# A change to a kernel

A Trainium2 kernel in Tile. Each change is traced through the code before it is run; then its result is given, and at the end why.

## The inputs

From the reference program:

~~~python
D_MODEL = 2048
BATCH = 1
SEQ = 512
DEPTH = 1
MIX_WIDTH = D_MODEL
FOURIER_HEAD_DIM = 128
FOURIER_HEADS = (MIX_WIDTH // 2) // FOURIER_HEAD_DIM
FOURIER_WIDTH = FOURIER_HEADS * FOURIER_HEAD_DIM
GMLP_HEAD_DIM = 128
GMLP_HEADS = (MIX_WIDTH - FOURIER_WIDTH) // GMLP_HEAD_DIM
GMLP_WIDTH = GMLP_HEADS * GMLP_HEAD_DIM
CHUNK = 128
IN_WIDTH = FOURIER_WIDTH + 2 * GMLP_WIDTH
D_FF = (-(-8 * D_MODEL // (3 * 256))) * 256
EPS = 1e-6
kernel_name = "hybrid_fnet_gmlp_encoder_block"
_drawn_inputs = setup_inputs
def setup_inputs(seed: int = 0) -> dict:
    key = jax.random.key(seed)
    ks = jax.random.split(key, 16)
    f32 = jnp.float32
    L = DEPTH
    x = jax.random.normal(ks[0], (BATCH, SEQ, D_MODEL), f32)
    norm_mix = 1.0 + 0.02 * jax.random.normal(ks[1], (L, D_MODEL), f32)
    w_in = jax.random.normal(ks[2], (L, D_MODEL, IN_WIDTH), f32) * D_MODEL ** -0.5
    w_fourier = jax.random.normal(ks[3], (L, FOURIER_HEADS, FOURIER_HEAD_DIM, FOURIER_HEAD_DIM), f32) * FOURIER_HEAD_DIM ** -0.5
    sgu_norm = 1.0 + 0.02 * jax.random.normal(ks[4], (L, GMLP_WIDTH), f32)
    w_spatial = jax.random.normal(ks[5], (L, GMLP_HEADS, CHUNK, CHUNK), f32) * CHUNK ** -0.5
    b_spatial = 1.0 + 0.02 * jax.random.normal(ks[6], (L, GMLP_HEADS, CHUNK), f32)
    w_out = jax.random.normal(ks[7], (L, MIX_WIDTH, D_MODEL), f32) * MIX_WIDTH ** -0.5
    norm_ffn = 1.0 + 0.02 * jax.random.normal(ks[8], (L, D_MODEL), f32)
    w_gate = jax.random.normal(ks[9], (L, D_MODEL, D_FF), f32) * D_MODEL ** -0.5
    w_up = jax.random.normal(ks[10], (L, D_MODEL, D_FF), f32) * D_MODEL ** -0.5
    w_down = jax.random.normal(ks[11], (L, D_FF, D_MODEL), f32) * D_FF ** -0.5
    norm_final = 1.0 + 0.02 * jax.random.normal(ks[12], (D_MODEL,), f32)
    return {"x": x, "norm_mix": norm_mix, "w_in": w_in, "w_fourier": w_fourier,
            "sgu_norm": sgu_norm, "w_spatial": w_spatial, "b_spatial": b_spatial,
            "w_out": w_out, "norm_ffn": norm_ffn, "w_gate": w_gate, "w_up": w_up,
            "w_down": w_down, "norm_final": norm_final}
def setup_inputs(seed=0):
    import zlib
    import numpy as np
    out = dict(_drawn_inputs(seed))
    spreads = {}
    factors = {'norm_mix': 3.354,
     'sgu_norm': 24.09,
     'b_spatial': 22.946,
     'norm_ffn': 13.978,
     'norm_final': 8.474}
    for name, (base, spread) in spreads.items():
        noise = np.random.default_rng([zlib.crc32(name.encode()), seed]).standard_normal(out[name].shape)
        drawn = base * np.exp(spread * noise) if base else spread * noise
        out[name] = __import__('jax').numpy.asarray(drawn.astype(out[name].dtype))
    for name, factor in factors.items():
        out[name] = (out[name] * factor).astype(out[name].dtype)
    return out
~~~

## The kernel

This version passes the check below.

~~~python
import math
from contextlib import ExitStack
import numpy as np
import concourse.bass as bass
import concourse.tile as tile
from concourse import mybir
from concourse._compat import with_exitstack
F32 = mybir.dt.float32
F32R = mybir.dt.float32r
BF16 = mybir.dt.bfloat16
AF = mybir.ActivationFunctionType
ALU = mybir.AluOpType
P = 128
D = 2048
S = 512
KT = D // P
NT = S // P
HEADS = 8
GW = HEADS * P
DFF = 5632
FT = DFF // P
EPS = 1e-6
U = 1024
GATE_AT = 2
WARM = 10
GELU_C = math.sqrt(2.0 / math.pi)
H = S // 2
QUADS = 10
@with_exitstack
def encoder_block(ctx, tc, a, out):
    nc = tc.nc
    mm = nc.tensor.matmul
    ctx.enter_context(tc.manual_schedule(engines={mybir.EngineType.SP}))
    const = ctx.enter_context(tc.tile_pool(name="const", bufs=1))
    wpool = ctx.enter_context(tc.tile_pool(name="w", bufs=3))
    hpool = ctx.enter_context(tc.tile_pool(name="h", bufs=2 * KT))
    spool = ctx.enter_context(tc.tile_pool(name="s", bufs=25))
    small = ctx.enter_context(tc.tile_pool(name="small", bufs=2))
    psum = ctx.enter_context(tc.tile_pool(name="ps", bufs=8, space=bass.MemoryType.PSUM))
    def bank(name):
        return psum.tile([P, S], F32, tag="ps", name=name)
    def slot(name, dtype=F32, shape=(P, U)):
        return spool.tile(list(shape), dtype, tag="s", name=name)
    def htile(name):
        return hpool.tile([P, S], F32R, tag="h", name=name)
    def weights(src, name, pieces=1):
        raw = wpool.tile([P, U], F32, tag="raw", name=f"raw_{name}")
        hi = wpool.tile([P, U], F32R, tag="hi", name=f"hi_{name}")
        lo = wpool.tile([P, U], F32R, tag="lo", name=f"lo_{name}")
        for i in range(pieces):
            c = slice(i * U // pieces, (i + 1) * U // pieces)
            nc.sync.dma_start(raw[:, c], src[:, c])
            if pieces > 1 and i == 0:
                nc.sync.dma_start(xrs[0][:, 1, :], a["xT"][0][:, 1, :])
            nc.scalar.copy(hi[:, c], raw[:, c])
            nc.vector.tensor_sub(lo[:, c], raw[:, c], hi[:, c])
        return hi, lo
    def mm3(ps, lhs, rhs, first, last):
        mm(ps, lhs[0], rhs[0], start=first, stop=False)
        mm(ps, lhs[0], rhs[1], start=False, stop=False)
        mm(ps, lhs[1], rhs[0], start=False, stop=last)
    g_mix = const.tile([P, KT], F32, name="g_mix")
    ones = const.tile([P, P], F32, name="ones")
    nc.vector.memset(ones, 1.0)
    ps = bank("warm")
    for _ in range(WARM):
        mm(ps[:, :P], ones, ones, start=True, stop=True)
    ident = const.tile([P, P], F32, name="ident")
    eps = const.tile([P, 1], F32, name="eps")
    nc.vector.memset(eps, EPS)
    g_sgu = const.tile([P, HEADS], F32, name="g_sgu")
    g_ffn = const.tile([P, KT], F32, name="g_ffn")
    def rsqrt(dst, ssq, scale, shape, name):
        n = shape[1]
        if n == S:
            w, x = slot(f"rsq_{name}", F32, (P, 2, S)), slot(f"rst_{name}", F32, (P, S))
            var, r, t = w[:, 0, :], w[:, 1, :], x
        else:
            w = small.tile([P, 3 * n], F32, tag=f"rsq{n}", name=f"rsq_{name}")
            var, r, t = w[:, :n], w[:, n : 2 * n], w[:, 2 * n :]
        nc.scalar.activation(t, ssq, AF.Sqrt, bias=eps, scale=scale)
        nc.vector.tensor_scalar(var, ssq, scale, EPS, op0=ALU.mult, op1=ALU.add)
        nc.vector.reciprocal(r, t)
        nc.vector.tensor_mul(var, var, r)
        nc.vector.tensor_add(var, var, t)
        nc.vector.reciprocal(r, var)
        nc.vector.tensor_scalar_mul(dst, r, 2.0)
    hT = []
    acc = slot("acc", F32, (P, S))
    xrs = {0: slot("xr0", F32, (P, 2, S))}
    nc.sync.dma_start(xrs[0][:, 0, :], a["xT"][0][:, 0, :])
    nc.sync.dma_start(g_mix, a["norm_mix"])
    def load_h(k):
        if k % 2 == 0 and k:
            xrs[k // 2] = slot(f"xr{k}", F32, (P, 2, S))
            nc.sync.dma_start(xrs[k // 2], a["xT"][k // 2])
        xr = xrs[k // 2][:, k % 2, :]
        hi, lo = htile(f"hhi{k}"), htile(f"hlo{k}")
        g = g_mix[:, k : k + 1]
        nc.scalar.mul(hi, xr, g)
        nc.vector.scalar_tensor_tensor(lo, xr, g, hi, op0=ALU.mult, op1=ALU.subtract)
        hT.append((hi, lo))
        if k == 0:
            nc.scalar.activation(acc, xr, AF.Square)
        else:
            sq = slot(f"sq{k}", F32, (P, S))
            nc.scalar.activation(sq, xr, AF.Square)
            nc.gpsimd.tensor_tensor(out=acc, in0=acc, in1=sq, op=ALU.add)
    def by_token(pss, units, nk, lhs, name, per_k=None, then=()):
        then = dict(then)
        for kk in range(nk // 2):
            hi, lo = weights(units[kk], f"{name}_{kk}", 2 if per_k is not None and kk == 0 else 1)
            for j in range(2):
                k = 2 * kk + j
                if per_k is not None:
                    per_k(k)
                h = lhs(k)
                c = slice(j * S, (j + 1) * S)
                for m in range(NT):
                    t = slice(m * P, (m + 1) * P)
                    mm3(pss[m], (h[0][:, t], h[1][:, t]), (hi[:, c], lo[:, c]), k == 0, k == nk - 1)
            for work in then.get(kk, ()):
                work()
    def by_feature(ps, units, nk, rhs, name):
        per = U // P
        for kk in range(nk // per):
            hi, lo = weights(units[kk], f"{name}_{kk}")
            for j in range(per):
                k = kk * per + j
                c = slice(j * P, (j + 1) * P)
                mm3(ps, (hi[:, c], lo[:, c]), rhs(k), k == 0, k == nk - 1)
    def split(src, dst):
        nc.scalar.copy(dst[0], src)
        nc.vector.tensor_sub(dst[1], src, dst[0])
    def pair(name, width=U):
        if width == U:
            return slot(name + "_hi", F32R), slot(name + "_lo", F32R)
        t = slot(name, F32R, (P, 2, S))
        return t[:, 0, :], t[:, 1, :]
    rstd = const.tile([P, NT], F32, name="rstd")
    rstdB = const.tile([P, S], F32, name="rstdB")
    yf = []
    def fourier_evacuate(pss, n, scaled):
        at = slot(f"a{n}a", F32, (P, 2, S)), slot(f"a{n}b", F32, (P, 2, S))
        av = [at[m // 2][:, m % 2, :] for m in range(NT)]
        for m in range(NT):
            if scaled:
                nc.scalar.mul(av[m], pss[m], rstd[:, m : m + 1])
            elif m % 2:
                nc.scalar.copy(av[m], pss[m])
            else:
                nc.vector.tensor_copy(av[m], pss[m])
        return av
    cls, cs, X = [None, None], [None, None], {}
    def fourier_classes(av, n, scaled):
        if not scaled:
            for m in range(NT):
                nc.vector.tensor_scalar_mul(av[m], av[m], rstd[:, m : m + 1])
        tmp = slot(f"at{n}", F32, (P, 2, S))
        e, o = tmp[:, 0, :], tmp[:, 1, :]
        c = slot(f"ac{n}a", F32, (P, 2, S)), slot(f"ac{n}b", F32, (P, 2, S))
        u, v, y0, y2 = c[0][:, 0, :], c[0][:, 1, :], c[1][:, 0, :], c[1][:, 1, :]
        nc.vector.tensor_sub(u, av[0], av[2])
        nc.vector.tensor_sub(v, av[1], av[3])
        nc.vector.tensor_add(e, av[0], av[2])
        nc.vector.tensor_add(o, av[1], av[3])
        nc.vector.tensor_add(y0, e, o)
        nc.vector.tensor_sub(y2, e, o)
        cls[n] = []
        for i, y in enumerate((u, v, y0, y2)):
            p = pair(f"cls{n}_{i}", S)
            split(y, p)
            cls[n].append(p)
    def both(x, c):
        return x[0][:, c], x[1][:, c]
    def head_columns(h):
        return slice((h % 4) * P, (h % 4 + 1) * P)
    def fourier_tokens(h):
        u, v, y0, y2 = (both(x, head_columns(h)) for x in cls[h // 4])
        ps = bank(f"dft{h}")
        b = ps.rearrange("p (b c) -> p b c", c=P)[:, 0::3, :]
        for i, (st, lo_) in enumerate(((u, 0), (v, 256))):
            mm3(b, st, both(par["tab"], slice(lo_, lo_ + 256)), i == 0, i == 1)
        b = ps.rearrange("p (b c) -> p b c", c=64)[:, 2::3, :]
        mm3(b, y2, both(par["tab"], slice(640, 768)), True, True)
        mm3(ps[:, 192:320], y0, both(par["tab"], slice(512, 640)), True, True)
        X[h] = pair(f"X{h}", S)
        split(ps, X[h])
    def fourier_features(h):
        c = head_columns(h)
        E, O = bank(f"E{h}"), bank(f"O{h}")
        mm3(E[:, :258], both(cs[h // 4][0], c), both(X[h], slice(0, 258)), True, True)
        mm3(O[:, :256], both(cs[h // 4][1], c), both(X[h], slice(256, 512)), True, True)
        w = slot(f"ey{h}", F32, (P, 2, S))
        Es, y = w[:, 0, :], w[:, 1, :]
        nc.scalar.copy(Es[:, :258], E[:, :258])
        for sign, op in ((1, ALU.add), (-1, ALU.subtract)):
            d = y[:, 1::4] if sign > 0 else y[:, 511::-4]
            nc.vector.tensor_tensor(d, Es[:, 0:128], O[:, 128:256], op=op)
            d = y[:, 2:256:4] if sign > 0 else y[:, 510:256:-4]
            nc.vector.tensor_tensor(d, Es[:, 128:192], O[:, 64:128], op=op)
            d = y[:, 4:256:4] if sign > 0 else y[:, 508:256:-4]
            nc.vector.tensor_tensor(d, Es[:, 193:256], O[:, 1:64], op=op)
        nc.vector.tensor_copy(y[:, 0::256], Es[:, 192:257:64])
        Y = pair(f"yf{h}", S)
        split(y, Y)
        yf.append(Y)
    par = {}
    def load_tables():
        par["tab"], par["wf"] = slot("tab"), slot("wf")
        nc.sync.dma_start(par["tab"], a["tables"])
        nc.sync.dma_start(par["wf"], a["w_fourier"])
    def split_tables():
        for k in ("tab", "wf"):
            raw, par[k] = par[k], pair(k + "s")
            split(raw, par[k])
    def fourier_weights(n):
        cs[n] = []
        for i in range(2):
            ps = bank(f"cs{n}_{i}")
            w = both(par["wf"], slice(n * S, (n + 1) * S))
            mm3(ps, both(par["tab"], slice(768 + i * P, 896 + i * P)), w, True, True)
            p = pair(f"csw{n}_{i}", S)
            split(ps, p)
            cs[n].append(p)
    def token_squares():
        ps = bank("ssq")
        for m in range(NT):
            mm(ps[:, m : m + 1], acc[:, m * P : (m + 1) * P], ones[:, 0:1], start=True, stop=True)
        rsqrt(rstd, ps[:, :NT], 1.0 / D, [P, NT], "mix")
    def token_squares_everywhere():
        ps = bank("ssqB")
        mm(ps, ones, acc, start=True, stop=True)
        rsqrt(rstdB, ps, 1.0 / D, [P, S], "mixB")
    def load_small():
        nc.sync.dma_start(ident, a["ident"])
        nc.sync.dma_start(g_sgu, a["sgu_norm"])
        nc.sync.dma_start(g_ffn, a["norm_ffn"])
    def load_spatial():
        par["wsp"], par["bB"] = slot("wsp"), slot("bB")
        nc.gpsimd.dma_start(par["wsp"], a["w_spatial"])
        nc.gpsimd.dma_start(par["bB"], a["b_spatial"].partition_broadcast(P))
    def split_spatial():
        raw, par["wsp"] = par["wsp"], pair("wsps")
        split(raw, par["wsp"])
    pss = [bank(f"a0_{m}") for m in range(NT)]
    by_token(pss, a["w_a"][0], KT, lambda k: hT[k], "a0", load_h, {5: [load_tables], 6: [load_small]})
    av0 = fourier_evacuate(pss, 0, False)
    pss = [bank(f"a1_{m}") for m in range(NT)]
    by_token(
        pss,
        a["w_a"][1],
        KT,
        lambda k: hT[k],
        "a1",
        then={
            1: [token_squares, split_tables],
            3: [lambda: fourier_classes(av0, 0, False)],
            5: [lambda: fourier_weights(0)],
            6: [lambda: fourier_weights(1)],
        },
    )
    av1 = fourier_evacuate(pss, 1, True)
    fourier_classes(av1, 1, True)
    def gelu2(z, s, dst):
        nc.vector.tensor_scalar(s, s, GELU_C * 0.044715, GELU_C, op0=ALU.mult, op1=ALU.add)
        nc.gpsimd.tensor_tensor(out=s, in0=s, in1=z, op=ALU.mult)
        nc.scalar.activation(s, s, AF.Tanh)
        nc.vector.scalar_tensor_tensor(dst, s, 1.0, z, op0=ALU.add, op1=ALU.mult)
    v2 = [slot(f"v2_{m}") for m in range(NT)]
    vss = const.tile([P, NT, 2], F32, name="vss")
    def tokens(h):
        return lambda: fourier_tokens(h)
    def features(h):
        return lambda: fourier_features(h)
    thens = (
        {0: [tokens(0)], **{h: [tokens(h), features(h - 1)] for h in range(1, HEADS)}},
        {0: [features(HEADS - 1)], 3: [token_squares_everywhere], 4: [load_spatial], 6: [split_spatial]},
    )
    for n in range(2):
        pss = [bank(f"v{n}_{m}") for m in range(NT)]
        by_token(pss, a["w_v"][n], KT, lambda k: hT[k], f"v{n}", then=thens[n])
        for m in range(NT):
            t = slot(f"vt{n}_{m}", F32, (P, 2, S))
            z, s = t[:, 0, :], t[:, 1, :]
            nc.scalar.mul(z, pss[m], rstd[:, m : m + 1])
            nc.scalar.activation(s, z, AF.Square)
            d = v2[m][:, n * S : (n + 1) * S]
            gelu2(z, s, d)
            nc.scalar.activation(s, d, AF.Square, accum_out=vss[:, m, n : n + 1])
    vsum = const.tile([P, NT], F32, name="vsum")
    nc.vector.tensor_add(vsum, vss[:, :, 0], vss[:, :, 1])
    vr = const.tile([P, NT], F32, name="vr")
    rsqrt(vr, vsum, 0.25 / GW, [P, NT], "sgu")
    nc.vector.tensor_scalar_mul(vr, vr, 0.5)
    vn = []
    for m in range(NT):
        hi, lo = pair(f"vn{m}")
        nc.scalar.mul(hi, v2[m], vr[:, m : m + 1])
        nc.vector.scalar_tensor_tensor(lo, v2[m], vr[:, m : m + 1], hi, op0=ALU.mult, op1=ALU.subtract)
        vn.append((hi, lo))
    sv = [t.rearrange("p (a b) -> p a b", b=S) for t in v2]
    def spatial(h):
        ps = bank(f"sv{h}")
        c = slice(h * P, (h + 1) * P)
        for n in range(NT):
            mm3(ps[:, n * P : (n + 1) * P], both(vn[n], c), both(par["wsp"], c), True, True)
        b = par["bB"][:, c].unsqueeze(1).to_broadcast([P, NT, P])
        nc.vector.scalar_tensor_tensor(
            sv[h // 2][:, h % 2, :].rearrange("p (n c) -> p n c", c=P),
            ps.rearrange("p (n c) -> p n c", c=P),
            g_sgu[:, h : h + 1],
            b,
            op0=ALU.mult,
            op1=ALU.add,
        )
    yg = []
    us = []
    def gate(h):
        z = us[h]
        nc.vector.scalar_tensor_tensor(z, z, 0.5, sv[h // 2][:, h % 2, :], op0=ALU.mult, op1=ALU.mult)
        Y = pair(f"yg{h}", S)
        split(z, Y)
        yg.append(Y)
    for h in range(HEADS):
        ps = bank(f"u{h}")
        by_feature(ps, a["w_u"][h], KT, lambda k: hT[k], f"u{h}")
        t = slot(f"ut{h}", F32, (P, 2, S))
        z, s = t[:, 0, :], t[:, 1, :]
        nc.vector.tensor_mul(z, ps, rstdB)
        nc.scalar.activation(s, z, AF.Square)
        gelu2(z, s, z)
        us.append(z)
        if h == GATE_AT:
            for i in range(HEADS):
                spatial(i)
            for i in range(h):
                gate(i)
        if h >= GATE_AT:
            gate(h)
    mix = yf + yg
    x2 = [[slot(f"x2_{m}_{i}") for i in range(2)] for m in range(NT)]
    def load_x(i):
        for m in range(NT):
            nc.sync.dma_start(x2[m][i], a["x"][m * P : (m + 1) * P, i * U : (i + 1) * U])
    def x2c(m, n):
        return x2[m][n // 2][:, (n % 2) * S : (n % 2 + 1) * S]
    xss = const.tile([P, NT, 4], F32, name="xss")
    h2 = []
    def transposes(n):
        for i in range(4):
            c = 4 * n + i
            ps = bank(f"xt{c}")
            for m in range(NT):
                nc.tensor.transpose(ps[:, m * P : (m + 1) * P], x2c(m, n)[:, i * P : (i + 1) * P], ident)
            hi, lo = htile(f"h2hi{c}"), htile(f"h2lo{c}")
            g = g_ffn[:, c : c + 1]
            nc.scalar.mul(hi, ps, g)
            nc.vector.scalar_tensor_tensor(lo, ps, g, hi, op0=ALU.mult, op1=ALU.subtract)
            h2.append((hi, lo))
    def squares(m, n, dst):
        j = small.tile([P, S], BF16, tag="sq", bufs=1, name=f"xsq{m}_{n}")
        nc.scalar.activation(j, x2c(m, n), AF.Square, accum_out=dst)
    for n in range(4):
        pss = [bank(f"o{n}_{m}") for m in range(NT)]
        by_token(pss, a["w_out"][n], KT, lambda k: mix[k], f"o{n}", then={4: [lambda: load_x(n)]} if n < 2 else {})
        for m in range(NT):
            nc.vector.tensor_add(x2c(m, n), pss[m], x2c(m, n))
            squares(m, n, xss[:, m, n : n + 1])
        transposes(n)
    xs = const.tile([P, NT], F32, name="xs")
    nc.vector.tensor_reduce(xs, xss, axis=mybir.AxisListType.X, op=ALU.add)
    rstd2 = const.tile([P, NT], F32, name="rstd2")
    rsqrt(rstd2, xs, 1.0 / D, [P, NT], "ffn")
    rg = rstdB
    def ffn_scales():
        ps = bank("rstd2B")
        for m in range(NT):
            dg = small.tile([P, P], F32, tag="dg", name=f"dg{m}")
            nc.vector.tensor_scalar_mul(dg, ident, rstd2[:, m : m + 1])
            mm(ps[:, m * P : (m + 1) * P], ones, dg, start=True, stop=True)
        nc.vector.tensor_copy(rg, ps)
    fss = const.tile([P, NT, 4], F32, name="fss")
    act = [None] * FT
    class Item:
        load = prep = run = out = late = staticmethod(lambda: None)
        def split_weights(self, raw, name):
            self.hi = wpool.tile([P, U], F32R, tag="hi", name=f"hi_{name}")
            self.lo = wpool.tile([P, U], F32R, tag="lo", name=f"lo_{name}")
            split(raw, (self.hi, self.lo))
    class RawUnit(Item):
        def __init__(self, src, name):
            self.src, self.name = src, name
        def load(self):
            self.raw = wpool.tile([P, U], F32, tag="raw", name=f"raw_{self.name}")
            nc.sync.dma_start(self.raw, self.src)
        def prep(self):
            self.split_weights(self.raw, self.name)
    pgu = {}
    acts = {}
    class GateUp(RawUnit):
        def __init__(self, f, up, kk):
            self.f, self.up, self.kk = f, up, kk
            super().__init__(a["w_up" if up else "w_gate"][f][kk], f"{'up' if up else 'g'}{f}_{kk}")
        def run(self):
            f, per = self.f, U // P
            if self.kk == 0:
                pgu[self.up] = bank(f"{'up' if self.up else 'g'}{f}")
            for j in range(per):
                k = self.kk * per + j
                c = slice(j * P, (j + 1) * P)
                mm3(pgu[self.up], (self.hi[:, c], self.lo[:, c]), h2[k], k == 0, k == KT - 1)
        def out(self):
            if self.kk == 0:
                return
            f = self.f
            if not self.up:
                if f == 0:
                    ffn_scales()
                if f % 2 == 0:
                    acts[f // 2] = slot(f"act{f // 2}", F32, (P, 2, S))
                self.z = acts[f // 2][:, f % 2, :]
                self.s = small.tile([P, S], F32, tag="act", bufs=1, name=f"s{f}")
                nc.vector.tensor_mul(self.z, pgu[0], rg)
                nc.scalar.activation(self.s, self.z, AF.Tanh, scale=0.5)
                pgu["gate"] = self
            else:
                s, z = pgu["gate"].s, pgu["gate"].z
                nc.vector.scalar_tensor_tensor(s, pgu[1], 0.5, rg, op0=ALU.mult, op1=ALU.mult)
                nc.vector.tensor_mul(z, z, s)
        def late(self):
            if self.kk and not self.up:
                nc.vector.scalar_tensor_tensor(self.z, self.s, 1.0, self.z, op0=ALU.add, op1=ALU.mult)
    ORDER = (1, 2, 5, 6, 3, 7, 4)
    usum = [slot(f"u{np_}", F32, (P, 2, S)) for np_ in range(2)]
    for np_ in range(2):
        nc.gpsimd.memset(usum[np_], 0.0)
    def out_block(k, t, np_):
        return x2c(2 * (k // 10 - 1) + t, 2 * np_ + k % 10 - 1)
    PRODUCTS = {}
    class Product(Item):
        def __init__(self, q, np_, i):
            self.q, self.np_, self.i, self.name = q, np_, i, f"{q}_{np_}_{i}"
        def load(self):
            k = {1: 11, 2: 21, 5: 12, 6: 22}.get(self.i)
            if k:
                r = PRODUCTS.setdefault((self.q, self.np_), {})
                r[k] = slot(f"w{k}_{self.q}_{self.np_}")
                nc.sync.dma_start(r[k], a["w_down"][2 * self.q + k // 10 - 1][2 * self.np_ + k % 10 - 1])
        def prep(self):
            i, r = self.i, PRODUCTS[self.q, self.np_]
            A1, A2 = acts[2 * self.q], acts[2 * self.q + 1]
            A11, A21, A12, A22 = A1[:, :, :H], A1[:, :, H:], A2[:, :, :H], A2[:, :, H:]
            if i == 5:
                r["x"] = slot(f"x{self.name}", F32, (P, 2, H))
                nc.vector.tensor_sub(r["x"], A21, A22)
            elif i == 6:
                nc.vector.tensor_sub(r["x"], r["x"], A11)
            elif i == 3:
                nc.vector.tensor_add(r["x"], r["x"], A12)
            elif i == 7:
                nc.vector.tensor_sub(r["x"], A11, A21)
            x = {1: A11, 2: A12, 4: A22}.get(i, r.get("x"))
            self.X = slot(f"X{self.name}", F32R, (P, 2, 2, H))
            if i == 5:
                nc.vector.tensor_add(r[11], r[11], r[12])
            elif i == 6:
                nc.vector.tensor_add(r[11], r[11], r[22])
            elif i == 7:
                nc.vector.tensor_add(r[12], r[12], r[22])
            elif i == 4:
                nc.vector.tensor_add(r[11], r[11], r[21])
            split(x, (self.X[:, 0], self.X[:, 1]))
            self.split_weights(r[{1: 11, 2: 21, 5: 11, 6: 11, 3: 22, 7: 12, 4: 11}[i]], f"d{self.name}")
        def run(self):
            i, r = self.i, PRODUCTS[self.q, self.np_]
            more = i in (2, 3)
            if not more:
                r["ps"] = [bank(f"d{self.name}_{t}") for t in range(2)]
                if i == 5:
                    r["ps5"] = r["ps"]
            elif i == 3:
                r["ps"] = r["ps5"]
            X = self.X
            self.ps = r["ps"]
            for j in range(2):
                c = slice(j * S, (j + 1) * S)
                hi, lo = self.hi[:, c], self.lo[:, c]
                for t in range(2):
                    l, p = slice(t * P, (t + 1) * P), self.ps[t]
                    mm(p, X[:, 0, j, l], hi, start=j == 0 and not more, stop=False, skip_group_check=True)
                    mm(p, X[:, 0, j, l], lo, start=False, stop=False, skip_group_check=True)
                    mm(p, X[:, 1, j, l], hi, start=False, stop=j == 1, skip_group_check=True)
        def out(self):
            i, np_ = self.i, self.np_
            for t in range(2):
                if i in (1, 6):
                    d = usum[np_][:, t, :]
                else:
                    d = out_block({2: 11, 5: 22, 3: 12, 7: 21, 4: 21}[i], t, np_)
                nc.vector.tensor_add(d, self.ps[t], d)
                if i == 7:
                    d = out_block(22, t, np_)
                    nc.vector.tensor_sub(d, d, self.ps[t])
    class Fold(Item):
        def __init__(self, np_):
            self.np_ = np_
        def out(self):
            for t in range(2):
                for k in (12, 21, 22):
                    d = out_block(k, t, self.np_)
                    nc.vector.tensor_tensor(d, d, usum[self.np_][:, t, :], op=ALU.add if k == 21 else ALU.subtract)
    fr = const.tile([P, NT], F32, name="fr")
    fs = const.tile([P, NT], F32, name="fs")
    rest = []
    def down(i, m, n, w):
        ps = bank(f"l{i}_{m}_{n}")
        for j in range(2):
            c = slice(j * S, (j + 1) * S)
            mm3(ps, both(rest[2 * i + j], slice(m * P, (m + 1) * P)), (w.hi[:, c], w.lo[:, c]), j == 0, j == 1)
        return ps
    class Last(RawUnit):
        def __init__(self, n):
            self.n = n
            super().__init__(a["w_down"][FT // 2 - 2][n], f"dk{n}")
        def run(self):
            self.ps = [down(0, m, self.n, self) for m in range(NT)]
        def out(self):
            tails[self.n].prep()
            for m in range(NT):
                nc.vector.tensor_add(x2c(m, self.n), self.ps[m], x2c(m, self.n))
    class Tail(RawUnit):
        def __init__(self, n):
            super().__init__(a["w_down"][FT // 2 - 1][n], f"dl{n}")
        def prep(self):
            self.hi, self.lo = pair(self.name)
            split(self.raw, (self.hi, self.lo))
            load_unit()
    class Split(Item):
        def __init__(self, i):
            self.i = i
        def out(self):
            for f in range(2):
                p = pair(f"al{self.i}_{f}", S)
                split(acts[FT // 2 - 2 + self.i][:, f, :], p)
                rest.append(p)
    items = []
    pending = []
    for q in range(FT // 4):
        for i in range(16):
            items.append(GateUp(4 * q + i // 4, i // 2 % 2, i % 2))
            if i > 0 and pending:
                items.append(pending.pop(0))
            if q == QUADS and i in (8, 14):
                items.append(Split(0) if i == 8 else Fold(0))
        pending = [Product(q, np_, i) for np_ in range(2) for i in ORDER]
    items += [Fold(1), Split(1)]
    items += [Last(n) for n in range(4)]
    tails = [Tail(n) for n in range(4)]
    units = [x for x in items if isinstance(x, RawUnit)]
    units[-1:] = [tails[0], units[-1], *tails[1:]]
    def load_unit():
        if units:
            units.pop(0).load()
    def drive(items, lead=8):
        for _ in range(3):
            load_unit()
        works = [x for x in items if not isinstance(x, (Split, Fold))]
        loaded = set()
        for x in works[:2]:
            yield x
            load_unit()
        behind = []
        k = 0
        for x in items:
            if x in works:
                if k + 2 < len(works):
                    y = works[k + 2]
                    y.prep()
                    if isinstance(y, RawUnit):
                        load_unit()
                for y in works[k : k + lead]:
                    if isinstance(y, Product) and y not in loaded:
                        y.load()
                        loaded.add(y)
                k += 1
            for y in behind:
                y.late()
            x.run()
            x.out()
            behind = [x]
    ENG = mybir.EngineType
    with tc.manual_schedule(engines={ENG.SP, ENG.PE, ENG.DVE, ENG.Activation, ENG.Pool}):
        for x in drive(items):
            x.prep()
    gB = [slot(f"gB{i}") for i in range(2)]
    for i in range(2):
        nc.sync.dma_start(gB[i], a["norm_final"][:, i * U : (i + 1) * U].partition_broadcast(P))
    for m in range(NT):
        o = [slot(f"o{m}_{i}") for i in range(2)]
        oc = [o[n // 2][:, (n % 2) * S : (n % 2 + 1) * S] for n in range(4)]
        for n in range(4):
            nc.vector.tensor_add(x2c(m, n), down(1, m, n, tails[n]), x2c(m, n))
            squares(m, n, fss[:, m, n : n + 1])
            final = m == NT - 1 and n == 3
            (nc.vector if final else nc.gpsimd).tensor_tensor(
                out=oc[n], in0=x2c(m, n), in1=gB[n // 2][:, (n % 2) * S : (n % 2 + 1) * S], op=ALU.mult
            )
        r = fr[:, m : m + 1]
        nc.vector.tensor_reduce(fs[:, m : m + 1], fss[:, m, :], axis=mybir.AxisListType.X, op=ALU.add)
        rsqrt(r, fs[:, m : m + 1], 1.0 / D, [P, 1], f"fin{m}")
        for n in range(4):
            if n % 2:
                nc.scalar.mul(oc[n], oc[n], r)
            else:
                nc.vector.tensor_scalar_mul(oc[n], oc[n], r)
            nc.sync.dma_start(out[m * P : (m + 1) * P, n * S : (n + 1) * S], oc[n])
def tables():
    p = np.arange(P)[:, None]
    def cs(k):
        x = 2.0 * np.pi * ((p * np.asarray(k)[None, :]) % S) / S
        return np.cos(x), np.sin(x)
    c1, s1 = cs(4 * np.arange(128) + 1)
    c2, s2 = cs(4 * np.arange(64) + 2)
    c0, _ = cs(4 * np.arange(65))
    _, s0 = cs(4 * np.arange(1, 64))
    x = 2.0 * np.pi * ((p * np.arange(P)[None, :]) % P) / P
    cols = [c1, -s1, -s1, -c1, c0, -s0, c2, -s2, np.cos(x) / 256.0, np.sin(x) / 256.0]
    return np.ascontiguousarray(np.concatenate(cols, axis=1).astype(np.float32))
def lay_out(inputs):
    i = {k: np.asarray(v) for k, v in inputs.items()}
    per = U // P
    def rows(w):
        k, n = w.shape
        w = w.reshape(k // 256, 2, P, n // S, S)
        return w.transpose(3, 0, 2, 1, 4).reshape(n // S, k // 256, P, U)
    def cols(w):
        k, n = w.shape
        w = w.reshape(k // U, per, P, n // P, P)
        return w.transpose(3, 0, 2, 1, 4).reshape(n // P, k // U, P, U)
    w_in = i["w_in"][0]
    a = {
        "x": i["x"][0],
        "xT": i["x"][0].T.reshape(KT // 2, 2, P, S).transpose(0, 2, 1, 3),
        "norm_mix": i["norm_mix"][0].reshape(KT, P).T,
        "w_a": rows(w_in[:, :GW]),
        "w_u": cols(w_in[:, GW : 2 * GW]),
        "w_v": rows(w_in[:, 2 * GW :]),
        "w_fourier": i["w_fourier"][0].transpose(1, 0, 2).reshape(P, GW),
        "sgu_norm": i["sgu_norm"][0].reshape(HEADS, P).T,
        "w_spatial": i["w_spatial"][0].transpose(2, 0, 1).reshape(P, GW),
        "b_spatial": i["b_spatial"].reshape(1, GW),
        "w_out": rows(i["w_out"][0]),
        "norm_ffn": i["norm_ffn"][0].reshape(KT, P).T,
        "w_gate": cols(i["w_gate"][0]),
        "w_up": cols(i["w_up"][0]),
        "w_down": rows(i["w_down"][0]).transpose(1, 0, 2, 3),
        "norm_final": i["norm_final"].reshape(1, D),
        "tables": tables(),
        "ident": np.eye(P, dtype=np.float32),
    }
    return {k: np.ascontiguousarray(v) for k, v in a.items()}
def kernel(**inputs):
    import concourse.bacc as bacc
    from concourse.bass_utils import run_bass_kernel_spmd
    nc = bacc.Bacc("TRN2", target_bir_lowering=False, num_devices=1)
    arrays = {f"in_{k}": v for k, v in lay_out(inputs).items()}
    aps = {
        k[3:]: nc.dram_tensor(k, v.shape, mybir.dt.from_np(v.dtype), kind="ExternalInput").ap()
        for k, v in arrays.items()
    }
    out = nc.dram_tensor("out_dram", (S, D), F32, kind="ExternalOutput").ap()
    with tile.TileContext(nc) as tc:
        encoder_block(tc, aps, out)
    r = run_bass_kernel_spmd(nc, [arrays], core_ids=[0])
    return r.results[0]["out_dram"].reshape(1, S, D)
~~~

## The check

Each version is built for the chip and then run in the instruction-level simulator with its race detector on. The run must end, and the outputs must be finite and agree with the reference within bounds. A version can fail by a data race, a semaphore race, a deadlock, NaN or inf, wrong values, a read of memory that it has not written, or a refusal by the build. The simulator fills memory that was never written with NaN and refuses most reads of bytes that still belong to an earlier tile. Tile gives a tile its slot at its first write; tiles of one tag take their slots in the order in which the code first writes them, while other ready work may be reordered; a deadlock over slots is found when the kernel is built.

## Change 1, to the kernel above

~~~diff
--- before.py
+++ after.py
@@ -26,6 +26,7 @@
 GELU_C = math.sqrt(2.0 / math.pi)
 H = S // 2
 QUADS = 10
+FIRST, BLOCKS = 4, 16
 @with_exitstack
 def encoder_block(ctx, tc, a, out):
     nc = tc.nc
@@ -34,7 +35,8 @@
     const = ctx.enter_context(tc.tile_pool(name="const", bufs=1))
     wpool = ctx.enter_context(tc.tile_pool(name="w", bufs=3))
     hpool = ctx.enter_context(tc.tile_pool(name="h", bufs=2 * KT))
-    spool = ctx.enter_context(tc.tile_pool(name="s", bufs=25))
+    spool = ctx.enter_context(tc.tile_pool(name="s", bufs=27))
+    dram = ctx.enter_context(tc.tile_pool(name="dram", bufs=1, space=bass.MemoryType.DRAM))
     small = ctx.enter_context(tc.tile_pool(name="small", bufs=2))
     psum = ctx.enter_context(tc.tile_pool(name="ps", bufs=8, space=bass.MemoryType.PSUM))
     def bank(name):
@@ -345,6 +347,7 @@
             nc.sync.dma_start(x2[m][i], a["x"][m * P : (m + 1) * P, i * U : (i + 1) * U])
     def x2c(m, n):
         return x2[m][n // 2][:, (n % 2) * S : (n % 2 + 1) * S]
+    xd = dram.tile([NT, 2, P, U], F32, name="xd")
     xss = const.tile([P, NT, 4], F32, name="xss")
     h2 = []
     def transposes(n):
@@ -368,6 +371,9 @@
             nc.vector.tensor_add(x2c(m, n), pss[m], x2c(m, n))
             squares(m, n, xss[:, m, n : n + 1])
         transposes(n)
+        if n % 2:
+            for m in range(NT):
+                nc.gpsimd.dma_start(xd[m, n // 2], x2[m][n // 2])
     xs = const.tile([P, NT], F32, name="xs")
     nc.vector.tensor_reduce(xs, xss, axis=mybir.AxisListType.X, op=ALU.add)
     rstd2 = const.tile([P, NT], F32, name="rstd2")
@@ -381,7 +387,8 @@
             mm(ps[:, m * P : (m + 1) * P], ones, dg, start=True, stop=True)
         nc.vector.tensor_copy(rg, ps)
     fss = const.tile([P, NT, 4], F32, name="fss")
-    act = [None] * FT
+    ad = dram.tile([FT // 2, P, 2, S], F32, name="ad")
+    cs_ = {}
     class Item:
         load = prep = run = out = late = staticmethod(lambda: None)
         def split_weights(self, raw, name):
@@ -398,6 +405,9 @@
             self.split_weights(self.raw, self.name)
     pgu = {}
     acts = {}
+    def keep(p):
+        if p < FT // 2 - 2:
+            nc.gpsimd.dma_start(ad[p], acts.pop(p))
     class GateUp(RawUnit):
         def __init__(self, f, up, kk):
             self.f, self.up, self.kk = f, up, kk
@@ -428,20 +438,131 @@
                 s, z = pgu["gate"].s, pgu["gate"].z
                 nc.vector.scalar_tensor_tensor(s, pgu[1], 0.5, rg, op0=ALU.mult, op1=ALU.mult)
                 nc.vector.tensor_mul(z, z, s)
+                if f % 2:
+                    keep(f // 2)
         def late(self):
             if self.kk and not self.up:
                 nc.vector.scalar_tensor_tensor(self.z, self.s, 1.0, self.z, op0=ALU.add, op1=ALU.mult)
     ORDER = (1, 2, 5, 6, 3, 7, 4)
-    usum = [slot(f"u{np_}", F32, (P, 2, S)) for np_ in range(2)]
-    for np_ in range(2):
-        nc.gpsimd.memset(usum[np_], 0.0)
+    usum = [None, None]
     def out_block(k, t, np_):
-        return x2c(2 * (k // 10 - 1) + t, 2 * np_ + k % 10 - 1)
+        return cs_[k, np_][:, t, :]
+    def xc(m, n):
+        return cs_[10 * (m // 2 + 1) + n % 2 + 1, n // 2][:, m % 2, :]
+    forms = {}
+    class Forms(Item):
+        def __init__(self, j):
+            self.j = j
+        def out(self):
+            j = self.j
+            raw = slot(f"hr{j}", F32, (P, 2, S))
+            x = slot(f"hx{j}", F32, (P, 4, H))
+            for i, h in enumerate((h2[j], h2[KT // 2 + j])):
+                nc.vector.tensor_add(raw[:, i, :], h[0], h[1])
+            A11, A21, A12, A22 = raw[:, 0, :H], raw[:, 0, H:], raw[:, 1, :H], raw[:, 1, H:]
+            nc.vector.tensor_sub(x[:, 0, :], A21, A22)
+            nc.vector.tensor_sub(x[:, 1, :], x[:, 0, :], A11)
+            nc.vector.tensor_add(x[:, 2, :], x[:, 1, :], A12)
+            nc.vector.tensor_sub(x[:, 3, :], A11, A21)
+            for i, (fa, fb) in enumerate(((5, 6), (3, 7))):
+                t = slot(f"hf{j}_{i}", F32R, (P, 2, 2, H))
+                split(x[:, 2 * i : 2 * i + 2, :], (t[:, 0], t[:, 1]))
+                forms[fa, j], forms[fb, j] = ((t[:, 0, k, :], t[:, 1, k, :]) for k in range(2))
+            for i, (k, c) in {1: (j, 0), 2: (KT // 2 + j, 0), 4: (KT // 2 + j, H)}.items():
+                forms[i, j] = both(h2[k], slice(c, c + H))
+    GORDER = (1, 6, 2, 7, 5, 4, 3)
+    class Matrix:
+        def __init__(self, p, up):
+            self.p, self.up, self.name = p, up, f"{'up' if up else 'g'}b{p}"
+            w = a["w_up" if up else "w_gate"]
+            self.src = {11: w[2 * p][0], 12: w[2 * p + 1][0], 21: w[2 * p][1], 22: w[2 * p + 1][1]}
+            self.r = {}
+    class Block(Item):
+        def __init__(self, m, i):
+            self.m, self.i = m, i
+        def load(self):
+            m = self.m
+            for k in {1: (11, 12, 22), 6: (21,)}.get(self.i, ()):
+                m.r[k] = slot(f"w{k}_{m.name}")
+                nc.sync.dma_start(m.r[k], m.src[k])
+        def prep(self):
+            i, r = self.i, self.m.r
+            add, sub = nc.vector.tensor_add, nc.vector.tensor_sub
+            if i == 6:
+                add(r[12], r[12], r[22])
+                add(r[11], r[11], r[12])
+            elif i == 7:
+                add(r[21], r[21], r[11])
+            elif i == 5:
+                sub(r[11], r[11], r[22])
+            self.split_weights(r[{1: 11, 6: 11, 2: 21, 7: 12, 5: 11, 4: 21, 3: 22}[i]], f"{self.m.name}_{i}")
+        def run(self):
+            m, i = self.m, self.i
+            if i == 1:
+                m.o = slot(f"o_{m.name}", F32, (P, 2, S)) if m.up else wpool.tile([P, 2, S], F32, tag="raw", name=f"o_{m.name}")
+                m.t = wpool.tile([P, 3, H], F32, tag="raw", name=f"t_{m.name}")
+            more = i in (2, 3)
+            m.r["ps", i] = m.r["ps", {2: 1, 3: 5}[i]] if more else bank(f"{m.name}_{i}")
+            ps = m.r["ps", i][:, :H]
+            for j in range(KT // 2):
+                c = slice(j * P, (j + 1) * P)
+                mm3b(ps, (self.hi[:, c], self.lo[:, c]), forms[i, j], j == 0 and not more, j == KT // 2 - 1)
+        def out(self):
+            m, i = self.m, self.i
+            ps, o = m.r["ps", i][:, :H], m.o
+            m1, u, w = (m.t[:, k, :] for k in range(3))
+            if i == 1:
+                nc.scalar.copy(m1, ps)
+            elif i == 6:
+                nc.vector.tensor_add(u, ps, m1)
+            elif i == 2:
+                nc.scalar.copy(o[:, 0, :H], ps)
+            elif i == 7:
+                nc.vector.tensor_add(w, ps, u)
+            elif i == 5:
+                nc.vector.tensor_sub(o[:, 1, H:], ps, w)
+            elif i == 4:
+                nc.vector.tensor_add(o[:, 0, H:], ps, w)
+            else:
+                nc.vector.tensor_sub(o[:, 1, :H], ps, u)
+                scale = rg.unsqueeze(1).to_broadcast([P, 2, S])
+                if not m.up:
+                    pgu["o"] = o
+                    pgu["t"] = slot(f"th{m.p}", F32, (P, 2, S))
+                    nc.vector.tensor_mul(o, o, scale)
+                    nc.scalar.activation(pgu["t"], o, AF.Tanh, scale=0.5)
+                else:
+                    nc.vector.scalar_tensor_tensor(o, o, 0.5, scale, op0=ALU.mult, op1=ALU.mult)
+                    nc.vector.tensor_mul(pgu["o"], pgu["o"], o)
+                    acts[m.p] = pgu["o"]
+                    keep(m.p)
+        def late(self):
+            if self.i == 3 and not self.m.up:
+                o = pgu["o"]
+                nc.vector.scalar_tensor_tensor(o, pgu["t"], 1.0, o, op0=ALU.add, op1=ALU.mult)
+    def mm3b(ps, lhs, rhs, first, last):
+        mm(ps, lhs[0], rhs[0], start=first, stop=False, skip_group_check=True)
+        mm(ps, lhs[0], rhs[1], start=False, stop=False, skip_group_check=True)
+        mm(ps, lhs[1], rhs[0], start=False, stop=last, skip_group_check=True)
+    class Outputs(Item):
+        def out(self):
+            for np_ in range(2):
+                usum[np_] = slot(f"u{np_}", F32, (P, 2, S))
+                nc.gpsimd.memset(usum[np_], 0.0)
+                for k in (11, 22, 12, 21):
+                    t = cs_[k, np_] = slot(f"x{k}_{np_}", F32, (P, 2, S))
+                    n = 2 * np_ + k % 10 - 1
+                    for i in range(2):
+                        nc.sync.dma_start(t[:, i, :], xd[2 * (k // 10 - 1) + i, np_, :, (n % 2) * S : (n % 2 + 1) * S])
     PRODUCTS = {}
     class Product(Item):
         def __init__(self, q, np_, i):
             self.q, self.np_, self.i, self.name = q, np_, i, f"{q}_{np_}_{i}"
         def load(self):
+            if self.i == 1 and self.np_ == 0:
+                for p in (2 * self.q, 2 * self.q + 1):
+                    acts[p] = slot(f"ac{p}", F32, (P, 2, S))
+                    nc.sync.dma_start(acts[p], ad[p])
             k = {1: 11, 2: 21, 5: 12, 6: 22}.get(self.i)
             if k:
                 r = PRODUCTS.setdefault((self.q, self.np_), {})
@@ -528,7 +649,7 @@
         def out(self):
             tails[self.n].prep()
             for m in range(NT):
-                nc.vector.tensor_add(x2c(m, self.n), self.ps[m], x2c(m, self.n))
+                nc.vector.tensor_add(xc(m, self.n), self.ps[m], xc(m, self.n))
     class Tail(RawUnit):
         def __init__(self, n):
             super().__init__(a["w_down"][FT // 2 - 1][n], f"dl{n}")
@@ -545,31 +666,60 @@
                 split(acts[FT // 2 - 2 + self.i][:, f, :], p)
                 rest.append(p)
     items = []
-    pending = []
-    for q in range(FT // 4):
-        for i in range(16):
-            items.append(GateUp(4 * q + i // 4, i // 2 % 2, i % 2))
-            if i > 0 and pending:
-                items.append(pending.pop(0))
-            if q == QUADS and i in (8, 14):
-                items.append(Split(0) if i == 8 else Fold(0))
-        pending = [Product(q, np_, i) for np_ in range(2) for i in ORDER]
-    items += [Fold(1), Split(1)]
+    units = [(f, up, kk) for f in range(FT) for up in range(2) for kk in range(2)]
+    for n, x in enumerate(units[: 4 * FIRST]):
+        items.append(GateUp(*x))
+        if n % 2 and n // 2 < KT // 2:
+            items.append(Forms(n // 2))
+    for p in range(FIRST // 2, (FIRST + BLOCKS) // 2):
+        for up in range(2):
+            m = Matrix(p, up)
+            items += [Block(m, i) for i in GORDER]
+    units = units[4 * (FIRST + BLOCKS) :]
+    products = [Product(q, np_, i) for q in range(QUADS) for np_ in range(2) for i in ORDER]
+    done = 0
+    LAG = 3
+    for n, x in enumerate(units):
+        items.append(GateUp(*x))
+        if n == 0:
+            items.append(Outputs())
+        if n == len(units) - 8:
+            items.append(Split(0))
+        want = min(len(products), len(products) * max(0, n + 1 - LAG) // (len(units) - LAG - 1))
+        items += products[done:want]
+        done = want
+    items += [Fold(0), Fold(1), Split(1)]
     items += [Last(n) for n in range(4)]
     tails = [Tail(n) for n in range(4)]
-    units = [x for x in items if isinstance(x, RawUnit)]
-    units[-1:] = [tails[0], units[-1], *tails[1:]]
+    works = [x for x in items if not isinstance(x, (Split, Fold, Forms, Outputs))]
+    todo = [x for x in works if isinstance(x, RawUnit)]
+    todo[-1:] = [tails[0], todo[-1], *tails[1:]]
+    ahead = [0]
+    loaded = set()
     def load_unit():
-        if units:
-            units.pop(0).load()
-    def drive(items, lead=8):
-        for _ in range(3):
-            load_unit()
-        works = [x for x in items if not isinstance(x, (Split, Fold))]
-        loaded = set()
+        ahead[0] -= 1
+    def load_ahead(k, lead=6):
+        for y in works[k : k + lead]:
+            if isinstance(y, RawUnit):
+                while todo and ahead[0] < 3 and y not in loaded:
+                    x = todo.pop(0)
+                    x.load()
+                    loaded.add(x)
+                    ahead[0] += 1
+            elif y not in loaded:
+                y.load()
+                loaded.add(y)
+        if k + lead > len(works):
+            while todo and ahead[0] < 3:
+                todo.pop(0).load()
+                ahead[0] += 1
+    def drive():
+        load_ahead(0)
         for x in works[:2]:
-            yield x
-            load_unit()
+            x.prep()
+            if isinstance(x, RawUnit):
+                load_unit()
+        load_ahead(2)
         behind = []
         k = 0
         for x in items:
@@ -579,10 +729,7 @@
                     y.prep()
                     if isinstance(y, RawUnit):
                         load_unit()
-                for y in works[k : k + lead]:
-                    if isinstance(y, Product) and y not in loaded:
-                        y.load()
-                        loaded.add(y)
+                load_ahead(k + 3)
                 k += 1
             for y in behind:
                 y.late()
@@ -591,8 +738,7 @@
             behind = [x]
     ENG = mybir.EngineType
     with tc.manual_schedule(engines={ENG.SP, ENG.PE, ENG.DVE, ENG.Activation, ENG.Pool}):
-        for x in drive(items):
-            x.prep()
+        drive()
     gB = [slot(f"gB{i}") for i in range(2)]
     for i in range(2):
         nc.sync.dma_start(gB[i], a["norm_final"][:, i * U : (i + 1) * U].partition_broadcast(P))
@@ -600,11 +746,11 @@
         o = [slot(f"o{m}_{i}") for i in range(2)]
         oc = [o[n // 2][:, (n % 2) * S : (n % 2 + 1) * S] for n in range(4)]
         for n in range(4):
-            nc.vector.tensor_add(x2c(m, n), down(1, m, n, tails[n]), x2c(m, n))
+            nc.vector.tensor_add(xc(m, n), down(1, m, n, tails[n]), xc(m, n))
             squares(m, n, fss[:, m, n : n + 1])
             final = m == NT - 1 and n == 3
             (nc.vector if final else nc.gpsimd).tensor_tensor(
-                out=oc[n], in0=x2c(m, n), in1=gB[n // 2][:, (n % 2) * S : (n % 2 + 1) * S], op=ALU.mult
+                out=oc[n], in0=xc(m, n), in1=gB[n // 2][:, (n % 2) * S : (n % 2 + 1) * S], op=ALU.mult
             )
         r = fr[:, m : m + 1]
         nc.vector.tensor_reduce(fs[:, m : m + 1], fss[:, m, :], axis=mybir.AxisListType.X, op=ALU.add)
@@ -663,7 +809,7 @@
 def kernel(**inputs):
     import concourse.bacc as bacc
     from concourse.bass_utils import run_bass_kernel_spmd
-    nc = bacc.Bacc("TRN2", target_bir_lowering=False, num_devices=1)
+    nc = bacc.Bacc("TRN2", target_bir_lowering=False, num_devices=1, dynamic_dma_scratch_size=8192)
     arrays = {f"in_{k}": v for k, v in lay_out(inputs).items()}
     aps = {
         k[3:]: nc.dram_tensor(k, v.shape, mybir.dt.from_np(v.dtype), kind="ExternalInput").ap()
~~~

### Trace

1. The hunks, in order.
   - `FIRST, BLOCKS = 4, 16` is added; tag "s" goes from 25 to 27 slots; a DRAM pool is added.
   - `xd`, a DRAM tile, gets a copy of each `x2[m][n // 2]` after odd `n`, from the GpSimd queue.
   - `act` goes; `ad` (DRAM) and `cs_` arrive. `keep(p)` stores finished activations and pops them from `acts`.
   - `GateUp.out` calls `keep`. The early `usum` slots go; `out_block` and the new `xc` read `cs_`.
   - `Forms` adds `hr`, `hx` and two `hf` slots per `j`. `Matrix`/`Block` add four `w` slots, `o_`/`t_` on tag "raw" (but the up matrix's `o_` on tag "s"), `th`, and PSUM banks. `Outputs` refills `usum` and `cs_`.
   - `Product.load` reloads `acts` from `ad`.
   - `Last.out` and the final loop use `xc` in place of `x2c`.
   - The item list and `drive` are rewritten with `load_ahead`.
   - The DMA scratch becomes 8192.

2. Does SBUF still fit?
   - Tag "s": 27 × 4096 = 110592 bytes. "w": three tags × 3 × 4096 = 36864. "h": 32 × 2048 = 65536. Subtotal 212992.
   - "const", with small tiles padded to 32 bytes: `ones` 512, `ident` 512, `rstdB` 2048, the rest 576, giving 3648.
   - "small": `rsq4` 2 × 64, `rsq1` 2 × 32, `sq` 1024, `act` 2048, `dg` 2 × 512, giving 4288.
   - The total is 220928. The Trainium skill gives 224 KiB active per partition and takes the descriptor scratch out of that. With 8192 bytes of scratch, about 221,000 remain, so roughly 100 bytes are spare. `t_` at 3072 bytes is under the 4096 of tag "raw". It fits if the argument counts bytes per partition.

3. The stores to DRAM: `nc.gpsimd.dma_start(xd[m, n // 2], x2[m][n // 2])` follows the adds for both halves of that tile, since it runs at `n` = 1 and 3. Source and destination are both [128, 1024] fp32. `Outputs` reads `xd[2 * (k // 10 - 1) + i, np_, ...]`, whose row and half match block `k`: k=22, i=1 gives m=3, columns S to 2S. `xd` is a tile of a pool, so the read is a tracked dependency on the write.

4. `ad`: `keep` skips p ≥ 20. Products cover q = 0..9, thus p = 0..19. Each p is stored by a GateUp (p = 0, 1) or by a Block (2..9), or by a later GateUp (10..19). GateUp units resume at `4 * 20`, f = 20, p = 10. q=9 needs p=18, 19; whether its early loads follow the store depends on the pacing of `want`. With 96 units left and 140 products, product 126 becomes available at about n = 86, while f = 39 ends at n = 79. The load is up to nine works ahead, about four units, so it still comes after.

5. The block algebra: u = ps6 + m1 and w = ps7 + u. The outputs are m1+m2, w+m4, u−m3 and m5−w. The bank of product 1 continues in 2, and the bank of 5 in 3, with `first` false there. `j == 0 and not more` starts each fresh bank. For i=6 the weight is w11+w12+w22, for 7 it is w21 added to that sum, and for 5 w22 is taken off. These orders agree with `GORDER`. No unwritten name is seen here.

6. Who still reads `x2`? `transposes` and the mixer loop do, before the FFN. The final loop was moved to `xc` for the add and the multiply, but between them stands `squares(m, n, fss[:, m, n : n + 1])`. No hunk touches the body of `squares`: `nc.scalar.activation(j, x2c(m, n), AF.Square, accum_out=dst)`. `x2c` still returns `x2[m][n // 2]`. So the last normalisation would square the residual before the FFN, while the values scaled are those in `cs_`. All m and n are visited, so all eight `x2` tiles have their last access after the whole FFN.

7. What does that late access do to slots? Tile releases a tile only after all its accessors. The eight `x2` slots of tag "s" therefore stay taken through `drive()`, leaving 27 − 8 = 19. Does the FFN need more than 19 at once?
   - `forms` keeps the two `hf` tiles of each `j` until the Blocks have run, so 16 for eight `j`.
   - `load_ahead(k + 3)` covers works k+3 to k+8. Block i=1 of the first matrix is work 16, loaded at k = 8 (three slots), and i=6 is work 17, loaded at k = 9 (one slot). That is four `w` slots, first released by Blocks that run after unit 15.
   - `act1` is taken at unit 9 (f=2, gate, kk=1) and stored only after unit 15.

8. Run by hand, with everything fixed in program order by the manual schedule.
   - Forms(0) follows unit 1. After Forms(4), at unit 9, the `hf` tiles number 10; with `act1` and four `w`, 15 of 19 are held.
   - Forms(5), at unit 11: `hr5`, `hx5` make 17; `hf5_0` and `hf5_1` fit in 19; `hr5` and `hx5` then go, leaving 12 + 1 + 4 = 17.
   - Forms(6), at unit 13: `hr6`, `hx6` bring it to 19. `hr6` has its last read in the `tensor_sub` of row 3, so `hf6_0` can take that slot: 12 + 1 + 4 + `hx6` + `hf6_0` = 19.
   - `hf6_1` then needs a slot at `split(x[:, 2:4, :], ...)`. `hx6` is read by that very split, so it cannot go first. `act1` waits for unit 15, `w` for the Blocks, earlier `hf` for the Blocks, `x2` for the final loop. All of these come later in the same engine orders. Nothing can free a slot.

9. Does a free slot come from elsewhere? `act0` is already released and not counted. `mix`, `vn`, `sv` and the tables end before `drive()`. `usum` and `cs_` are not yet written. The 27 are all accounted for. A small miscount would not rescue it: the Blocks alone need 16 `hf`, four `w` and `th`, which is 21 with only 19.

10. Ranking: the unchanged `squares` first holds eight slots and closes a wait cycle at `hf6_1`, on every schedule; the build should find it. Had it run, the same line would give a wrong final `rstd`, but that lies behind the deadlock. The forecast is a slot deadlock.

Verdict before the run: it deadlocks (chance of passing: 3 in 100).

### Result

The version deadlocked.

~~~text
DeadlockException: Deadlock detected!
Tile t_upb9_7675 (needed by I-7701, InstTensorCopy from kernel.py::515) is waiting for a slot of tag 'raw' of pool 'w' (bufs=3); all of that tag's slots are held by o_gb9_7452, raw_g20_0_7637, raw_g20_1_7671.
If the tiles on a line above must be live at the same time, raise bufs= for their tag or give some of them another tag.
  line 819, in kernel: with tile.TileContext(nc) as tc:
~~~

## Trying a fix

Tag "raw" of pool "w" has three slots. `t_upb9` asks for one, while `o_gb9`, `raw_g20_0` and `raw_g20_1` hold all three. `o_gb9` stays until the last Block of `upb9` stores it. `load_ahead(k + 3)` reaches work k+8, so it loads `g20_0` before the last gate Block runs and `g20_1` before the first up Block. The splits that release them come at the last two up Blocks, behind that Block's `nc.scalar.copy(m1, ps)`: a cycle. The added `o_`/`t_` tiles on "raw" beside `ahead[0] < 3` set it off. While a Block is current, one unit may be loaded ahead; moving a tile to "s" would cost a slot there. `squares` must also take `xc`: at the end it still squares the old `x2`.

~~~diff
--- before.py
+++ after.py
@@ -362,7 +362,7 @@
             nc.vector.scalar_tensor_tensor(lo, ps, g, hi, op0=ALU.mult, op1=ALU.subtract)
             h2.append((hi, lo))
-    def squares(m, n, dst):
+    def squares(m, n, dst, at=x2c):
         j = small.tile([P, S], BF16, tag="sq", bufs=1, name=f"xsq{m}_{n}")
-        nc.scalar.activation(j, x2c(m, n), AF.Square, accum_out=dst)
+        nc.scalar.activation(j, at(m, n), AF.Square, accum_out=dst)
     for n in range(4):
         pss = [bank(f"o{n}_{m}") for m in range(NT)]
@@ -700,7 +700,8 @@
         ahead[0] -= 1
     def load_ahead(k, lead=6):
+        room = 1 if isinstance(works[k - 3], Block) else 3
         for y in works[k : k + lead]:
             if isinstance(y, RawUnit):
-                while todo and ahead[0] < 3 and y not in loaded:
+                while todo and ahead[0] < room and y not in loaded:
                     x = todo.pop(0)
                     x.load()
@@ -748,5 +749,5 @@
         for n in range(4):
             nc.vector.tensor_add(xc(m, n), down(1, m, n, tails[n]), xc(m, n))
-            squares(m, n, fss[:, m, n : n + 1])
+            squares(m, n, fss[:, m, n : n + 1], xc)
             final = m == NT - 1 and n == 3
             (nc.vector if final else nc.gpsimd).tensor_tensor(
~~~

During `upb9`, "raw" holds `o_gb9`, `t_upb9` and one unit. `g20_1` is loaded after `g20_0` is prepared, one work before its own prep, so no unit is missing. The final squares now read the FFN result. Tag "s" peaks near 26 of 27 with `Forms(7)` and near 25 among the products, by hand count. The product phase has not yet been reached by a build, so a second slot shortage or a scratch limit is the main risk. Chance of passing: 77 in 100.

The patched version passed the check.

The run confirms that the build ends and the values agree; the patched version was not run on a chip. The patch cures the fault. It gives up a little prefetch: `g20_1` is now loaded five works later, one before its prep. No run tested the `squares` hunk alone, so its need rests on the code. The forecast's slot peaks on tag "s" are hand counts that the pass does not prove.

## Why change 1 failed

The rule, from the message and the code: a prefetch may take a slot of a tag only if that slot's release does not stand behind a tile that still has to take one and for which no other slot of the tag comes free. Before the change tag "raw" held only loads, at most three ahead, each freed by its own split. Matrices before the last escape because Blocks, not RawUnits, fill the window at their first Block, where `t_` is taken.

On a chip. The build stops while the instructions are being ordered, so no program exists and nothing reaches a chip.

The trace in hindsight. The forecast of a deadlock was right, but by a wrong cause.

Steps 7 to 9 decided it. Step 8's "Nothing can free a slot" is refuted: `o_gb9` is first written after all Forms, so `hf6_1` got its slot. Step 7's "stay taken through `drive()`", the premise, and step 9's "with only 19" fall by count: the 16 `hf` and four `w` of one matrix already need 20 slots, yet the Blocks ran up to `upb9`, so `x2` did not hold eight of the 27 by then. The likely reason is that the final `squares` calls stand outside the manual section and read only `x2`, so they may be ordered early; the message does not show that reason. Step 10's "closes a wait cycle at `hf6_1`" falls too.

Step 4's "up to nine works ahead" is eight. Step 5's output "u−m3" is not what the code computes: the bank of 5 continues in 3, and `tensor_sub(o[:, 1, :H], ps, u)` gives m5+m3−u. Its weight for 7 is wrong too: Block 7 splits `r[12]`, which is w12+w22; the sum it forms in `r[21]` is the weight of product 4.

Step 1 noted `o_`/`t_` on "raw", but no step counted that tag's live tiles. The wrong `squares` operand of step 6 is real by the code; no run shows its effect, and the patched version removes it with `xc`.

To carry over. When a change adds long-lived tiles to a tag that a load-ahead also fills, count that tag's live tiles where one phase hands over to the next, with the prefetch window in numbers.
